# A change to a kernel

A Trainium2 kernel in raw Bass. Each change is traced through the code before it is run; then its result is given, and at the end why.

## The inputs

From the reference program:

~~~python
D_MODEL = 1024
BATCH = 1
SEQ = 256
DEPTH = 2
N_EVEN = (DEPTH + 1) // 2
N_ODD = DEPTH // 2
EPS = 1e-6
LRU_WIDTH = D_MODEL // 2
LRU_BLOCKS = 8
LRU_BLOCK = LRU_WIDTH // LRU_BLOCKS
CONV_W = 4
LRU_C = 8.0
FOX_HEADS = 8
FOX_HEAD_DIM = (D_MODEL // 2) // FOX_HEADS
FOX_WIDTH = FOX_HEADS * FOX_HEAD_DIM
Q_BLOCK = 128
EVEN_SPLITS = [LRU_WIDTH, 2 * LRU_WIDTH, 2 * LRU_WIDTH + FOX_WIDTH, 2 * LRU_WIDTH + 2 * FOX_WIDTH, 2 * LRU_WIDTH + 3 * FOX_WIDTH]
EVEN_IN = 2 * LRU_WIDTH + 3 * FOX_WIDTH + FOX_HEADS
GLA_HEADS = 4
GLA_DK = (D_MODEL // 2) // GLA_HEADS
GLA_DV = D_MODEL // GLA_HEADS
GLA_RANK = 16
GLA_TAU = 16.0
GLA_CHUNK = 64
GLA_KW = GLA_HEADS * GLA_DK
GLA_VW = GLA_HEADS * GLA_DV
ODD_SPLITS = [GLA_KW, 2 * GLA_KW, 2 * GLA_KW + GLA_VW, 2 * GLA_KW + 2 * GLA_VW]
ODD_IN = 2 * GLA_KW + 2 * GLA_VW + GLA_RANK
D_FF = 2816
N_EXPERTS = 8
TOP_K = 2
D_FF_EXPERT = 3584
N_MIXERS = 4
GROUP_W = D_MODEL // N_MIXERS
HEAD_DIM = 64
FFN_RESID = 0.5
SC_WIDTH = 3
def setup_inputs(seed=0):
    out = dict(first_inputs(seed))
    for name, value in second_inputs(seed + 1).items():
        if name != "x":
            out[name + "_2"] = value
    return out
def setup_inputs(seed=0):
    import zlib
    import numpy as np
    out = dict(_drawn_inputs(seed))
    spreads = {}
    factors = {'ev_ga_b': 8.0,
     'ev_gx_b': 8.0,
     'ev_f_b': 84.68,
     'od_gate_b': 8.159,
     'rk_k_a_2': 32.498,
     'od_head_norm': 2.757}
    for name, (base, spread) in spreads.items():
        noise = np.random.default_rng([zlib.crc32(name.encode()), seed]).standard_normal(out[name].shape)
        drawn = base * np.exp(spread * noise) if base else spread * noise
        out[name] = __import__('jax').numpy.asarray(drawn.astype(out[name].dtype))
    for name, factor in factors.items():
        out[name] = (out[name] * factor).astype(out[name].dtype)
    return out
~~~

## The kernel

This version passes the check below. Parts that the changes do not touch are left out, as marked.

~~~python
import math
from contextlib import ExitStack
import concourse.bass as bass
from concourse import mybir
F32 = mybir.dt.float32
F32R = mybir.dt.float32r
ALU = mybir.AluOpType
ACT = mybir.ActivationFunctionType
AX = mybir.AxisListType
P = 128
S = 256
TT = S // P
D = 1024
KT = D // P
# ... lines 15 to 18 left out
RING = 6
# ... lines 20 to 36 left out
MIX_ORDER = (2, 3, 0, 1, 6, 7, 4, 5)
# ... lines 38 to 45 left out
def build(nc, A, out):
    ctx = ExitStack()
    with ctx:
# ... lines 49 to 79 left out
        MOE = phase("moe", groups=NE * GROUPS, w1=A["od_exp_w1"][0], w3=A["od_exp_w3"][0], w2=A["od_exp_w2"][0])
        HY = []
        for l in range(2):
# ... lines 83 to 85 left out
            ou = phase("out", w=A["w_out_2"][l], order=MIX_ORDER)
# ... lines 87 to 91 left out
        for ph in plan:
# ... lines 93 to 97 left out
        WHI = sb("whi_ring", [P, RING, 1024], F32R)
        WLO = sb("wlo_ring", [P, RING, 1024], F32R)
        XHI_AT = -(-nc.sbuf_base // 32) * 32
        X2 = sb("x2", [P, KT, 2, S], F32R)
        XHI, XLO = X2[:, :, 0, :], X2[:, :, 1, :]
        H = sb("h", [P, TT, D])
        HID = sb("hid", [P, 2, S])
        HIDHI = sb("hidhi", [P, 2, S], F32R)
        HIDLO = sb("hidlo", [P, 2, S], F32R)
        SIL = sb("sil", [P, 2, S])
# ... lines 108 to 122 left out
        ARENA_AT = -(-nc.sbuf_base // 32) * 32
# ... lines 124 to 144 left out
        YB = [[BANK[4 + 2 * t + h] for h in range(2)] for t in range(TT)]
# ... lines 146 to 166 left out
        raw_full = [sem(f"raw_full{i}") for i in range(RING)]
# ... lines 168 to 257 left out
        def rounded(name, *dims):
            n = math.prod(dims)
            t_ = nc.alloc_sbuf_tensor_at(name, [P, *dims], F32R, offset=ARENA_AT + 4 * over[0])
# ... lines 261 to 329 left out
        def wait(eng, name, n):
            if not isinstance(n, int) or n > 0:
                eng.wait_ge(s[name], n)
        @block.sync
        def _(sp):
            def load(c_, slot, src):
                if not isinstance(c_, int) or c_ >= RING:
                    sp.wait_ge(s["lo_ready"], c_ - RING + 1)
                sp.dma_start(RAW[:, slot, :].rearrange("p (k n) -> p k n", k=src.shape[1]) if src.shape[1] * src.shape[2] == 1024
                             else RAW[:, slot, 0:src.shape[1] * src.shape[2]].rearrange("p (k n) -> p k n", k=src.shape[1]),
                             src).then_inc(raw_full[slot], 16)
# ... lines 341 to 347 left out
            for ph in plan:
                c0 = ph["c0"]
                if ph["kind"] == "proj":
                    for _, n, pieces in ph["units"]:
                        for i, x, k0, kn in pieces:
                            load(c0 + i, (c0 + i) % RING, columns(ph["w"][k0 * P:(k0 + kn) * P, :], x, n))
                elif ph["kind"] == "out":
                    for i, kt in enumerate(ph.get("order", range(KT))):
                        load(c0 + i, (c0 + i) % RING, rows(ph["w"], kt * P))
                elif ph["kind"] == "moe":
                    for G in range(N_GROUPS + 1):
                        e, g = divmod(G, GROUPS)
                        if G < N_GROUPS:
                            for a, w in enumerate((ph["w1"], ph["w3"])):
                                for j in range(4):
                                    c_ = m_chunk(G, 4 * a + j)
                                    src = w[e][2 * j * P:(2 * j + 2) * P, g * GW:(g + 1) * GW]
                                    load(c_, c_ % RING, src.rearrange("(k p) n -> p k n", p=P))
                        if G > 0:
                            e, g = divmod(G - 1, GROUPS)
                            for j in range(4):
                                c_ = m_chunk(G, (8 if G < N_GROUPS else 0) + j)
                                load(c_, c_ % RING, rows(ph["w2"][e], g * GW + j * P))
                else:
# ... lines 372 to 374 left out
                    def w13(e, j, c_, slot):
                        for w in (w1, w3):
                            load(c_, slot % RING, columns(w[e], j * P, P))
                            c_, slot = c_ + 1, slot + 1
                    w13(0, 0, c0, c0)
                    w13(0, 1, c0 + 2, c0 + 2)
                    load(c0 + 4, (c0 + 4) % RING, rows(w2, 0))
                    with sp.Fori(1, F // 2) as i:
                        b = c0 + 6 * i - 1
                        w13(0, 2 * i, b, c0 + 5)
                        load(b + 2, (c0 + 7) % RING, rows(w2, (2 * i - 1) * P))
                        w13(0, 2 * i + 1, b + 3, c0 + 8)
                        load(b + 5, (c0 + 10) % RING, rows(w2, (2 * i) * P))
                    load(c0 + 3 * F - 1, (c0 + 3 * F - 1) % RING, rows(w2, (F - 1) * P))
# ... lines 389 to 397 left out
        def _(pool):
# ... lines 399 to 448 left out
            for i, g in enumerate(gbc_list):
# ... lines 450 to 474 left out
        def row_bank(q, n, t):
            return BANK[2 + 2 * (q % 2) + t][:, 0:n] if n > 256 else BANK[q % 2][:, t * n:(t + 1) * n]
        def counter():
            n = {}
            def nxt(name, by=1):
# ... lines 480 to 485 stand in the diff
            return width.get(c_, 1024) if isinstance(c_, int) else 1024
        @block.tensor
        def _(pe):
            nxt = counter()
            mm = nc.tensor.matmul
            tr = nc.tensor.transpose
            def wslot(slot, k):
                return (WHI[:, slot, :].rearrange("p (k n) -> p k n", k=k),
                        WLO[:, slot, :].rearrange("p (k n) -> p k n", k=k))
            def x_wait(first, kt):
                if first:
                    pe.wait_ge(s["x_ready"], nxt("x_ready"))
            def unit(ph, u, lo=0, hi=KT, banks=None):
                row, n, pieces = ph["units"][u]
                q = ph["q0"] + u
                if lo == 0:
                    wait(pe, "bank_free", q if banks else q - 1)
                for i, _, k0, kn in pieces:
                    c_ = ph["c0"] + i
                    wh, wl = (w[:, c_ % RING, 0:kn * n].rearrange("p (k n) -> p k n", k=kn) for w in (WHI, WLO))
                    for kt in range(max(k0, lo), min(k0 + kn, hi)):
                        kk = kt - k0
                        if kk == 0:
                            wait(pe, "lo_ready", c_ + 1)
                        x_wait(u == 0, kt)
                        for t in range(TT if row else 1):
                            for a, (w, x) in enumerate(((wh, XHI), (wh, XLO), (wl, XHI))):
                                st, sp_ = (kt == 0 and a == 0), (kt == KT - 1 and a == 2)
                                if row:
                                    last = mm(banks[t] if banks else row_bank(q, n, t), x[:, kt, t * P:(t + 1) * P], w[:, kk, :],
                                              start=st and (n > 256 or t == 0), stop=sp_, skip_group_check=True)
# ... lines 517 to 519 left out
                        if kk == kn - 1:
                            last.then_inc(s["chunk_used"], 1)
            def up(c_, slot, q, qb, first, n):
                wait(pe, "bank_free", q - 1)
                for half in range(2):
                    wait(pe, "lo_ready", c_ + half + 1)
                    wh, wl = wslot((slot + half) % RING, KT)
                    bank = BANK[2 * qb + half]
                    def by_high(start, stop):
                        for kt in range(KT):
                            if first and half == 0:
                                pe.wait_ge(s["x_ready"], nxt("x_ready"))
                            mm_ = mm(bank[:, :], wh[:, kt, :], X2[:, kt, :, :].rearrange("p a n -> p (a n)"),
                                     start=(start and kt == 0), stop=(stop and kt == KT - 1), skip_group_check=True)
                        return mm_
                    def by_low(start, stop):
                        for kt in range(KT):
                            mm_ = mm(bank[:, 0:S], wl[:, kt, :], XHI[:, kt, :], start=(start and kt == 0),
                                     stop=(stop and kt == KT - 1), skip_group_check=True)
                        return mm_
                    if half == 0:
                        by_high(True, False)
                        by_low(False, True).then_inc(s["chunk_used"], 1)
                    else:
                        by_low(True, False)
                        by_high(False, True).then_inc(s["chunk_used"], 1)
            def down(c_, slot, t_, b, banks, start=False, stop=False):
                wait(pe, "lo_ready", c_ + 1)
                wait(pe, "hid_ready", t_ + 1)
                wh, wl = WHI[:, slot % RING, :], WLO[:, slot % RING, :]
                for t, pair in enumerate(banks):
                    for a, (x, w) in enumerate(((HIDHI, wh), (HIDHI, wl), (HIDLO, wh))):
# ... lines 552 to 560 stand in the diff
                c_, q, t_ = cs + 6 * m, qs + 2 * m, ts + 2 * m
# ... lines 562 to 575 stand in the diff
            def moe_dense():
                def up(c_, slot, prior):
                    if not (isinstance(prior, int) and prior == 0):
                        pe.wait_ge(s["m_hidlo"], 2 * prior)
                    for i in range(8):
                        pe.wait_ge(s["lo_ready"], c_ + i + 1)
                        wh, wl = halves(slot + i)
                        for kk in range(2):
                            kt = 2 * (i % 4) + kk
                            for t in range(TT):
                                ts = slice(t * P, (t + 1) * P)
                                for a, (x, w) in enumerate(((XHI, wh), (XHI, wl), (XLO, wh))):
                                    last = mm(BANK[2 * (i // 4) + t][:, :], x[:, kt, ts], w[:, kk, :],
                                              start=(kt == 0 and a == 0), stop=(kt == KT - 1 and a == 2))
                        last.then_inc(s["chunk_used"], 1)
                def down(c_, slot, start=False, stop=False):
                    for j in range(4):
                        pe.wait_ge(s["lo_ready"], c_ + j + 1)
                        wh, wl = WHI[:, (slot + j) % RING, :], WLO[:, (slot + j) % RING, :]
                        for t in range(TT):
                            for a, (x, w) in enumerate(((DHIDHI, wh), (DHIDHI, wl), (DHIDLO, wh))):
                                for h in range(2):
                                    last = mm(YB[t][h][:, :], x[:, t, j * P:(j + 1) * P], w[:, h * 512:(h + 1) * 512],
                                              start=(start and j == 0 and a == 0), stop=(stop and j == 3 and a == 2),
                                              skip_group_check=True)
                        last.then_inc(s["chunk_used"], 1)
# ... lines 602 to 612 left out
                for G in range(GROUPS):
                    up(m_chunk(G, 0), m_chunk(G, 0), G)
                    if G:
                        pe.wait_ge(s["m_hidlo"], 2 * G)
                        down(m_chunk(G, 8), m_chunk(G, 8), start=(G == 1))
                    turn_hidden(G)
                with pe.Fori(1, NE) as e:
                    for g in range(GROUPS):
                        slot = MOE["c0"] - 4 + 12 * g
                        c_ = slot + 12 * GROUPS * e
                        up(c_, slot, GROUPS * e + g)
                        down(c_ + 8, slot + 8)
                        turn_hidden(GROUPS * e + g)
                pe.wait_ge(s["m_hidlo"], 2 * N_GROUPS)
                down(m_chunk(N_GROUPS, 0), m_chunk(N_GROUPS, 0), stop=True)
            def moe_sparse():
# ... lines 629 to 643 left out
                def aux(G, half):
                    e, g = divmod(G, GROUPS)
                    u = 2 * (g - 1) + half
                    if g in (1, 2) and e == 0:
                        wait(pe, "aux_free", naux[0])
# ... lines 649 to 652 left out
                    elif g in (1, 2):
# ... lines 654 to 656 left out
                    elif g >= 3 and e % 2 == 1 and e < NE - 1:
# ... lines 658 to 663 left out
                def up_half(G, half):
# ... lines 665 to 667 left out
                    wait(pe, ("m_silu", "m_hid")[half], G - 1)
# ... lines 669 to 671 left out
                    for j in range(4):
# ... lines 673 to 676 left out
                        pe.wait_ge(s["lo_ready"], c_ + 1)
                        wh, wl = halves(c_)
                        for kk in range(2):
                            kt = 2 * j + kk
                            for a, (x, w) in enumerate(((xh, wh), (xh, wl), (xl, wh))):
                                last = mm(bank[:, :], x[:, kt, slots], w[:, kk, :],
                                          start=(kt == 0 and a == 0), stop=(kt == KT - 1 and a == 2))
                        last.then_inc(s["chunk_used"], 1)
                        if j == 1:
                            aux(G, half)
                def turn_hidden(G):
                    pe.wait_ge(s["m_hid"], G + 1)
                    wait(pe, "m_hidlo", G)
# ... lines 690 to 692 left out
                def down_group(G, first):
                    e, g = divmod(G, GROUPS)
                    pe.wait_ge(s["m_hidlo"], G + 1)
                    if g == 0:
                        wait(pe, "yel_ready", 2 * e)
                    for j in range(4):
                        c_ = first + j
                        pe.wait_ge(s["lo_ready"], c_ + 1)
                        wh, wl = WHI[:, c_ % RING, :], WLO[:, c_ % RING, :]
                        for a, (x, w) in enumerate(((HIDGHI, wh), (HIDGHI, wl), (HIDGLO, wh))):
# ... lines 703 to 706 left out
                        last.then_inc(s["chunk_used"], 1)
# ... lines 708 to 736 left out
            def turn_norm(after_experts=False):
# ... lines 738 to 740 left out
                for _ in range(2 if after_experts else 1):
                    pe.wait_ge(s["h_ready"], nxt("h_ready", 2) - 1)
                    keep_busy(bank, 5)
                    pe.wait_ge(s["ssq_ready"], nxt("ssq_ready", 2) - 1)
                    keep_busy(bank, 4)
                turn_tiles()
            def turn_tiles():
                for t in range(TT):
                    pe.wait_ge(s["diag_ready"], nxt("diag_ready"))
# ... lines 750 to 752 left out
            def even_mixer(pr, ou):
# ... lines 754 to 756 left out
                def turn_columns(first, last_):
                    for t in range(first, last_):
# ... lines 759 to 791 left out
                pe.wait_ge(s["sig_ready"], 8)
                turn_columns(1, 3)
                u(13)
                x_at = nxt("x_ready", KT) - KT
                def out_part(kt, t):
                    c_ = ou["c0"] + kt
# ... lines 798 to 812 stand in the diff
                    wait(pe, "logit_ready", v - 1)
                    wait(pe, "bank_free", pr["q0"] + 12 + 2 * (h // 2))
                    mm(BANK[2 + v % 2][:, 0:n], Q[o:o + 64, h // 2, t * P:(t + 1) * P], K[o:o + 64, h // 2, 0:n],
                       start=True, stop=False)
                    mm(BANK[2 + v % 2][:, 0:n], SEL[:, h, :], NCT[:, 0:n], start=False, stop=True)\
                        .then_inc(s["score_ready"], 1)
                def turn_probs(v):
                    t = v % 2
                    pe.wait_ge(s["prob_ready"], v + 1)
                    wait(pe, "probt_copied", v - 1 if v <= 8 else v)
# ... lines 823 to 848 left out
                for v in range(16):
                    if v < 8:
                        u(14 + v // 2, v % 2 * KT // 2, (v % 2 + 1) * KT // 2)
                    else:
# ... lines 853 to 856 left out
                        out_part((v - 8) % 4, (v - 8) // 4)
                    turn_probs(v)
                    if v + 2 < 16:
                        scores(v + 2)
                    if v:
                        values(v - 1)
# ... lines 863 to 871 stand in the diff
                    unit(pr, k, lo, hi, banks)
                u(0)
                u(1)
                pe.wait_ge(s["bank_free"], q0 + 1)
                pe.wait_ge(s["router_ready"], 32)
                for i in range(4):
# ... lines 878 to 897 left out
                def inside(h0):
                    for t in range(TT):
                        for h in (h0, h0 + 1):
                            mm(out_of(t, h), SCT[:, t, h * P:(h + 1) * P], OV[:, t, h * 256:(h + 1) * 256],
                               start=(h % 2 == 0), stop=True, skip_group_check=True)
# ... lines 903 to 909 left out
                def across(n):
                    t, o = n // 2, 64 * (n % 2)
                    pe.wait_ge(s["state_ready"], n)
                    for h in range(4):
                        last = mm(out_of(t, h)[o:o + 64, :], EB[:, h, n * 64:(n + 1) * 64], ST[:, h, :], start=False,
                                  stop=True, skip_group_check=True)
# ... lines 916 to 943 left out
                x_at = nxt("x_ready", KT) - KT
                for kt in range(KT):
                    c_ = ou["c0"] + kt
                    if kt == 2:
                        pe.wait_ge(s["og_ready"], 2)
                        turn_part(2)
# ... lines 950 to 964 stand in the diff
                    for a, (w, x) in enumerate(((0, XHI), (1, XHI), (0, XLO))):
                        last = mm(BANK[2][0:NE, 0:S], RTP[w][:, kt, :], x[:, kt, :],
                                  start=(kt == 0 and a == 0), stop=(kt == KT - 1 and a == 2))
                last.then_inc(s["score_ready"], 1)
                pe.wait_ge(s["logit_ready"], 17)
# ... lines 970 to 979 left out
            def hybrid(l, pr, ou):
# ... lines 981 to 1001 left out
                for j, (a, b) in enumerate(((0, 32), (32, 64), (64, 128))):
# ... lines 1003 to 1057 left out
                for lv in R(1, 6):
# ... lines 1059 to 1070 left out
                    for t in R(TT):
# ... lines 1072 to 1076 left out
                        elif lv == 1:
# ... lines 1078 to 1110 left out
                for i in R(2):
                    at_ = 2 * i * P
                    mm(BANK[6][:, at_:at_ + S].rearrange("p (a s) -> p a s", a=TT), pick[0:4, at_ + 64:at_ + 64 + P], both,
                       start=(i == 0), stop=False, skip_group_check=True)
                for t in R(TT):
                    for h in R(4):
                        o, i, _, hc = heads(h)
                        last = mm(BANK[6][o:o + 64, (2 * i + t) * P:(2 * i + t + 1) * P], VR[:, t, hc], WT[:, h, :],
                                  start=False, stop=True, skip_group_check=True)
# ... lines 1120 to 1128 left out
                for n in R(1, 3):
                    t, ts = chunk(n)
                    for h in R(4):
                        o, i, _, hc = heads(h)
                        last = mm(BANK[(4, 7)[n - 1]][o:o + 64, i * 64:(i + 1) * 64],
                                  UW[ts, t, h, 64:P], RB[ts, t, hc], start=True, stop=True)
                last.then_inc(s["phi_psi_mm"], 1)
                for h in R(4):
                    o, i, _, hc = heads(h)
                    for n in R(3):
                        t, ts = chunk(n)
                        dst = state_at(n, h)
                        mm(dst, RB[ts, t, hc], UW[ts, t, h, 0:64], start=(n < 2 and i == 0), stop=False,
                           skip_group_check=True)
                        last = mm(dst, RK[ts, t, hc], RV[ts, t, hc], start=False, stop=True, skip_group_check=True)
                last.then_inc(s["phi_psi_mm"], 1)
                u(18)
                def advance(n):
                    pe.wait_ge(s["state_in"], 4 * l + n + 1)
                    for h in R(4):
                        o, i, _, _ = heads(h)
                        last = mm(state_at(n, h), MT[o:o + 64, n - 1, i, :],
                                  STS[o:o + 64, n - 1, i, :], start=False, stop=True, skip_group_check=True)
# ... lines 1152 to 1165 left out
                for h in R(4):
                    o, i, hs, hc = heads(h)
                    for t in R(TT):
                        dst = BANK[3][o:o + 64, i * S + t * P:i * S + (t + 1) * P]
                        mm(dst, UW[:, t, h, 0:64], BR[:, t, hs], start=(i == 0 and t == 0), stop=False, skip_group_check=True)
                        mm(dst, RV[:, t, hc], KR[:, t, hs], start=False, stop=False, skip_group_check=True)
# ... lines 1172 to 1175 left out
                for n in R(1, 4):
                    for h in R(4):
                        o, i, _, _ = heads(h)
                        ts = slice(n * 64, (n + 1) * 64)
                        last = mm(BANK[3][o:o + 64, i * S + n * 64:i * S + (n + 1) * 64], STS[o:o + 64, n - 1, i, :],
                                  G[o:o + 64, i, ts], start=False, stop=True, skip_group_check=True)
# ... lines 1182 to 1188 left out
                for pos, kt in enumerate(MIX_ORDER):
                    c_ = ou["c0"] + pos
                    if pos == 0:
                        pe.wait_ge(s["uu_ready"], l + 1)
                    if pos == 2:
# ... lines 1194 to 1201 left out
                            last = mm(BANK[0][:, t * P:(t + 1) * P], ZR2[:, t:t + 1].broadcast_to([P, P]), IDENT[:, :],
                                      start=True, stop=True)
                        last.then_inc(s["z_mm"], 1)
                    if pos == 4:
                        pe.wait_ge(s["yr_ready"], l + 1)
# ... lines 1207 to 1221 stand in the diff
            tr(BANK[0][:, 0:KT], FIRST_ROWS, IDENT[0:KT, 0:KT]).then_inc(s["first_tp"], 1)
            pe.wait_ge(s["first_ready"], 1)
            keep_busy(3, 11)
            nxt("ssq_ready", 2)
            turn_tiles()
# ... lines 1227 to 1239 left out
            for l in range(2):
                f1, pr, ou, f2 = HY[l]
# ... lines 1242 to 1247 left out
                hybrid(l, pr, ou)
# ... lines 1249 to 1251 left out
        def _(act):
            nxt = counter()
# ... lines 1254 to 1256 left out
            def split_hi(c_, slot, n=1024):
                if isinstance(c_, int):
                    act.wait_ge(raw_full[slot], 16 * (c_ // RING + 1))
                    wait(act, "chunk_used", c_ - RING + 1)
                nc.scalar.copy(WHI[:, slot, 0:n], RAW[:, slot, 0:n]).then_inc(s["hi_ready"], 1)
            def ahead(c_, lead=LEAD, end=N_CHUNKS):
                while top[0] < min(c_ + lead + 1, end):
                    split_hi(top[0], top[0] % RING, words(top[0]))
# ... lines 1265 to 1267 left out
            def norm():
                for t in range(TT):
                    act.wait_ge(s["h_ready"], nxt("h_ready"))
                    mean_square(t)
            def mean_square(t):
                af(HN[:, t, :], H[:, t, :], ACT.Square, scale=D ** -0.5, accum_out=STAT[:, t:t + 1])\
                    .then_inc(s["ssq_ready"], 1)
                act.wait_ge(s["ssq_ready"], nxt("ssq_ready"))
                af(STAT[:, 34 + t:35 + t], STAT[:, t:t + 1], ACT.Sqrt, bias=EPS_COL).then_inc(s["root_of_ssq"], 1)
            def gain(name):
                for b in range(4):
                    act.wait_ge(s["tp_ready"], nxt("tp_ready"))
                    for j in range(2):
                        kt = 2 * b + j
                        af(XHI[:, kt, :], BANK[4 + b][:, j * S:(j + 1) * S], ACT.Copy, scale=col(name, kt))\
                            .then_inc(s["xhi_ready"], 1)
            def ffn(ph, m=0, T=None, n=S):
                T = T or ph["tiles"]
                cs, qs = ph["c0"], ph["q0"]
                def split(k, m_):
                    if isinstance(m_, int) and cs + k + 6 * m_ >= N_CHUNKS:
                        return
                    act.wait_ge(raw_full[(cs + k) % RING], 16 * ((cs + k) // RING + 1) + 16 * m_)
                    act.wait_ge(s["chunk_used"], cs + k - RING + 1 + 6 * m_)
                    split_hi(None, (cs + k) % RING)
                def silu(t_, m_):
                    b, n_ = (qs + t_) % 2, ph["t0"] + t_ + 1 + 2 * m_
                    act.wait_ge(s["gate_ready"], n_)
                    af(SIL[:, b, 0:n], GATE[:, b, 0:n], ACT.Silu).then_inc(s["silu_ready"], 1)
                def gate_lo(t_, m_):
                    b = (qs + t_) % 2
                    act.wait_ge(s["chunk_used"], cs + (3 * t_ if t_ else 1) + 6 * m_)
                    nc.scalar.copy(GATE_LO[:, b, :], BANK[2 * b][:, S:2 * S]).then_inc(s["gate_lo"], 1)
                def up_lo(t_, m_):
                    b = (qs + t_) % 2
                    act.wait_ge(s["chunk_used"], cs + (3 * t_ + 1 if t_ else 2) + 6 * m_)
                    nc.scalar.copy(UP_LO[:, b, :], BANK[2 * b + 1][:, S:2 * S]).then_inc(s["up_lo"], 1)
                    silu(t_, m_)
# ... lines 1306 to 1314 left out
                with act.Fori(0, T // 2 - 2) as i:
# ... lines 1316 to 1321 left out
                for j in (T - 2, T - 1):
# ... lines 1323 to 1327 left out
                split(3 * T + 2, m)
                top[0] = min(cs + 3 * ph["tiles"] + LEAD, N_CHUNKS)
                load_root()
            def moe_dense():
                def silus(n, used):
                    act.wait_ge(s["chunk_used"], used)
# ... lines 1334 to 1342 left out
                for b in range(4):
                    act.wait_ge(s["m_tp"], b + 1)
                    for j in range(2):
                        kt = 2 * b + j
                        af(XHI[:, kt, :], BANK[4 + b][:, j * S:(j + 1) * S], ACT.Copy, scale=col("norm_ffn1", kt))\
# ... lines 1348 to 1355 left out
                with act.Fori(1, NE) as e:
                    for g in range(GROUPS):
                        first = MOE["c0"] - 4 + 12 * g
                        n = GROUPS * e + g
                        for i in range(12):
                            c_ = first + i + LEAD
                            act.wait_ge(raw_full[c_ % RING], 16 * (c_ // RING + 1) + 16 * (12 * GROUPS // RING) * e)
                            act.wait_ge(s["chunk_used"], c_ - RING + 1 + 12 * GROUPS * e)
                            split_hi(None, c_ % RING)
                            if i == 7:
                                silus(n, first + 8 + 12 * GROUPS * e)
# ... lines 1367 to 1370 left out
            def moe_sparse():
                naux = [0]
                def aux(G, half):
# ... lines 1374 to 1381 left out
                    elif g >= 3 and e % 2 == 1 and e < NE - 1:
# ... lines 1383 to 1391 left out
                def group(G, i):
                    if i == 1:
                        aux(G, 0)
                    if i == 3:
                        act.wait_ge(s["chunk_used"], m_chunk(G, 3) + 1)
                        wait(act, "m_hid", G)
# ... lines 1398 to 1402 left out
                def expert_out(e, used):
                    act.wait_ge(s["chunk_used"], used)
# ... lines 1405 to 1414 left out
                        ahead(m_chunk(G, i), LEAD, end)
                        group(G, i)
                    if G and G % GROUPS == 0:
                        expert_out(G // GROUPS - 1, m_chunk(G, 11) + 1)
                hidden_hi(N_GROUPS - 1)
                for i in range(4):
# ... lines 1421 to 1435 stand in the diff
                    af(STAT[:, 18 + t:19 + t], STAT[:, 8 + t:9 + t], ACT.Sqrt).then_inc(s["root_of_y"], 1)
            def even_mixer(pr, ou):
                c0, q0, oc = pr["c0"], pr["q0"], ou["c0"]
                def evict(u, dst, func, scale=1.0):
                    act.wait_ge(s["chunk_used"], c0 + u + 4)
# ... lines 1441 to 1444 left out
                act.wait_ge(s["chunk_used"], c0 + 5)
# ... lines 1446 to 1479 left out
                def hi(kt, src):
                    nc.scalar.copy(XHI[:, kt, :], src).then_inc(s["evhi_ready"], 1)
                def copy(v):
                    t = v % 2
                    act.wait_ge(s["probt_ready"], v + 1)
                    wait(act, "pv_ready", v - 1)
# ... lines 1486 to 1488 left out
                def exps(v):
                    n = (v % 2 + 1) * P
                    act.wait_ge(s["logit_ready"], v + 1)
                    wait(act, "probt_ready", v - 1)
# ... lines 1493 to 1496 left out
                for v in range(16):
# ... lines 1498 to 1510 left out
                    if v == 7:
                        act.wait_ge(s["chunk_used"], c0 + 21)
# ... lines 1513 to 1533 left out
            def odd_mixer(pr, ou):
                c0, q0, oc = pr["c0"], pr["q0"], ou["c0"]
                def evict(u, dst):
                    act.wait_ge(s["chunk_used"], c0 + u + 1)
                    act.wait_ge(s["bank_free"], q0 + u)
                    nc.scalar.copy(dst, BANK[(q0 + u) % 2][:, 0:S]).then_inc(s["bank_free"], 1)
                def evict_rows(u, banks, dst, func=ACT.Copy):
                    act.wait_ge(s["chunk_used"], c0 + 4 * u - 23)
                    act.wait_ge(s["bank_free"], q0 + u)
                    o = (u - 9) % 2 * 512
                    for t in range(TT):
                        last = af(dst[:, t, o:o + 512], banks[t], func)
# ... lines 1546 to 1605 left out
            def gain_part(name, b):
                act.wait_ge(s["tp_ready"], nxt("tp_ready"))
# ... lines 1608 to 1619 left out
            def hybrid(l, pr, ou):
# ... lines 1621 to 1624 left out
                def evict(u, dst, func=ACT.Copy):
                    act.wait_ge(s["chunk_used"], last_of(u) + 1)
# ... lines 1627 to 1675 left out
                for lv in R(1, 6):
# ... lines 1677 to 1680 left out
                    if lv == 3:
                        act.wait_ge(s["chunk_used"], last_of(11) + 1)
# ... lines 1683 to 1700 left out
                def hi(kt, n, src):
                    nc.scalar.copy(XHI[:, kt:kt + n, :], src).then_inc(s["mixhi_ready"], 1)
                act.wait_ge(s["chunk_used"], last_of(19) + 1)
# ... lines 1704 to 1751 left out
            for l in range(2):
                f1, pr, ou, f2 = HY[l]
# ... lines 1754 to 1766 left out
        def _(dve):
            nxt = counter()
# ... lines 1769 to 1775 left out
            def split_lo(slot, n=1024):
                V_.tensor_tensor(WLO[:, slot, 0:n], RAW[:, slot, 0:n], WHI[:, slot, 0:n].bitcast(F32), ALU.subtract)\
                    .then_inc(s["lo_ready"], 1)
# ... lines 1779 to 1809 left out
            def norm(keep=False):
                for t in range(TT):
                    dve.wait_ge(s["ssq_ready"], nxt("ssq_ready"))
                    link(V_.tensor_scalar(STAT[:, 36 + t:37 + t], STAT[:, t:t + 1], EPS, None, ALU.add))
                    dve.wait_ge(s["root_of_ssq"], nxt("root_of_ssq"))
# ... lines 1815 to 1818 left out
            def gain(name):
                for b in range(4):
                    dve.wait_ge(s["xhi_ready"], nxt("xhi_ready", 2))
# ... lines 1822 to 1826 left out
            def ffn(ph, m=0, T=None, n=S):
                T = T or ph["tiles"]
                cs, qs, ts = ph["c0"], ph["q0"], ph["t0"]
                def split(k, m_):
                    if isinstance(m_, int) and cs + k + 6 * m_ >= N_CHUNKS:
                        return
                    dve.wait_ge(s["hi_ready"], cs + k + 1 + 6 * m_)
                    split_lo((cs + k) % RING)
                def gate(j, m_):
                    qb, t_ = (qs + j) % 2, ts + j + 2 * m_
                    dve.wait_ge(s["gate_lo"], t_ + 1)
                    V_.tensor_tensor(GATE[:, qb, :], GATE_LO[:, qb, :], BANK[2 * qb][:, 0:S], ALU.add)\
                        .then_inc(s["gate_ready"], 1)
                def hidden(j, m_):
                    qb, b, t_ = (qs + j) % 2, (ts + j) % 2, ts + j + 2 * m_
                    dve.wait_ge(s["up_lo"], t_ + 1)
                    V_.tensor_tensor(UP[:, qb, :], UP_LO[:, qb, :], BANK[2 * qb + 1][:, 0:S], ALU.add)\
                        .then_inc(s["bank_free"], 1)
                    dve.wait_ge(s["bank_free"], qs + j + 1 + 2 * m_)
                    dve.wait_ge(s["silu_ready"], t_ + 1)
                    V_.tensor_tensor(HID[:, b, 0:n], SIL[:, qb, 0:n], UP[:, qb, 0:n], ALU.mult)\
                        .then_inc(s["hid_made"], 1)
                    dve.wait_ge(s["hid_made"], t_ + 1)
                    V_.tensor_copy(HIDHI[:, b, 0:n], HID[:, b, 0:n]).then_inc(s["hidhi_made"], 1)
                    dve.wait_ge(s["hidhi_made"], t_ + 1)
                    V_.tensor_tensor(HIDLO[:, b, 0:n], HID[:, b, 0:n], HIDHI[:, b, 0:n].bitcast(F32), ALU.subtract)\
                        .then_inc(s["hid_ready"], 1)
# ... lines 1854 to 1862 left out
                with dve.Fori(0, T // 2 - 2) as i:
# ... lines 1864 to 1869 left out
                for j in (T - 2, T - 1):
# ... lines 1871 to 1875 left out
                split(3 * T + 2, m)
                top[0] = min(cs + 3 * ph["tiles"] + LEAD, N_CHUNKS)
            def moe_dense():
# ... lines 1879 to 1888 left out
                for kt in range(KT):
                    dve.wait_ge(s["xgh_ready"], 2 * (kt // 2) + 2)
                    V_.scalar_tensor_tensor(XLO[:, kt, :], BANK[4 + kt // 2][:, (kt % 2) * S:(kt % 2 + 1) * S],
                                            col("norm_ffn1", kt), XHI[:, kt, :].bitcast(F32), ALU.mult, ALU.subtract)\
# ... lines 1893 to 1900 left out
                with dve.Fori(1, NE) as e:
                    for g in range(GROUPS):
                        first = MOE["c0"] - 4 + 12 * g
                        n = GROUPS * e + g
                        for i in range(12):
                            c_ = first + i + LEAD
                            dve.wait_ge(s["hi_ready"], c_ + 1 + 12 * GROUPS * e)
                            split_lo(c_ % RING)
# ... lines 1909 to 1915 left out
            def moe_sparse():
# ... lines 1917 to 1925 left out
                def aux(G, half):
# ... lines 1927 to 1933 left out
                    elif g >= 3 and e % 2 == 1 and e < NE - 1:
# ... lines 1935 to 1944 left out
                def group(G, i):
# ... lines 1946 to 1951 left out
                    if i == 7:
                        dve.wait_ge(s["m_silu"], G + 1)
                        dve.wait_ge(s["chunk_used"], m_chunk(G, 7) + 1)
# ... lines 1955 to 1970 left out
                for i in range(4):
                    ahead(m_chunk(N_GROUPS, i), LEAD, end)
                expert_out(NE - 1)
                for t in range(TT):
                    for h in range(2):
# ... lines 1976 to 1984 stand in the diff
                for t in range(TT):
                    y_wait(ph, t)
                    V_.tensor_tensor(H[:, t, :], H[:, t, :], YT[t], ALU.add).then_inc(s["h_ready"], 1)
            ngbc = [0]
            def gains_wait():
                i = ngbc[0]
                dve.wait_ge(gbc_full[i % 2], 16 * (i // 2 + 1))
                ngbc[0] += 1
                return i % 2
# ... lines 1994 to 2001 stand in the diff
                        V_.tensor_tensor(HN[:, t, hs], YB[t][h][:, :], GBC[:, gi, hs], ALU.mult)                            .then_inc(s["y_gained"], 1)
                    dve.wait_ge(s["y_ssq"], nxt("y_ssq"))
                    V_.tensor_scalar(STAT[:, 8 + t:9 + t], STAT[:, 4 + t:5 + t], STAT[:, 6 + t:7 + t], EPS,
                                     ALU.add, ALU.add).then_inc(s["y_mean"], 1)
                mark("gbc_used")
                for t in range(TT):
                    dve.wait_ge(s["root_of_y"], nxt("root_of_y"))
                    y, c_ = inverse_root(STAT[:, 18 + t:19 + t], 8 + t, 0.5 * resid, 1.5 * resid)
                    link(V_.tensor_tensor(STAT[:, 16 + t:17 + t], y, c_, ALU.mult))
                    dve.wait_ge(s["y_gained"], nxt("y_gained", 2))
# ... lines 2012 to 2025 left out
            def even_mixer(pr, ou):
                c0, q0, oc = pr["c0"], pr["q0"], ou["c0"]
                def evict(u, dst):
                    ahead(c0 + u + 3)
                    dve.wait_ge(s["chunk_used"], c0 + u + 4)
# ... lines 2031 to 2033 left out
                dve.wait_ge(s["chunk_used"], c0 + 1)
# ... lines 2035 to 2094 left out
                def logits(v):
# ... lines 2096 to 2098 left out
                    wait(dve, "prob_ready", v - 1)
# ... lines 2100 to 2111 left out
                def lo(kt, src):
                    dve.wait_ge(s["evhi_ready"], kt + 1)
                    V_.tensor_tensor(XLO[:, kt, :], src, XHI[:, kt, :].bitcast(F32), ALU.subtract)\
# ... lines 2115 to 2159 left out
            def odd_mixer(pr, ou):
                c0, q0, oc = pr["c0"], pr["q0"], ou["c0"]
                ahead(c0)
                dve.wait_ge(s["chunk_used"], c0 + 1)
# ... lines 2164 to 2208 left out
                for n in range(3):
                    dve.wait_ge(s["upd_ready"], n + 1)
                    wait(dve, "state_ready", n)
# ... lines 2212 to 2252 left out
            def gain_part(name, b):
                dve.wait_ge(s["xhi_ready"], nxt("xhi_ready", 2))
# ... lines 2255 to 2321 left out
            def hybrid(l, pr, ou):
# ... lines 2323 to 2326 left out
                def used(u):
                    dve.wait_ge(s["chunk_used"], last_of(u) + 1)
# ... lines 2329 to 2601 left out
            for t in range(TT):
                dve.wait_ge(s["ssq_ready"], nxt("ssq_ready"))
                link(V_.tensor_scalar(STAT[:, 36 + t:37 + t], STAT[:, t:t + 1], EPS, None, ALU.add))
                dve.wait_ge(s["root_of_ssq"], nxt("root_of_ssq"))
# ... lines 2606 to 2611 left out
            for l in range(2):
                f1, pr, ou, f2 = HY[l]
# ... lines 2614 to 2653 left out
~~~

## The check

Each version is built for the chip and then run in the instruction-level simulator with its race detector on. The run must end, and the outputs must be finite and agree with the reference within bounds. A version can fail by a data race, a semaphore race, a deadlock, NaN or inf, wrong values, a read of memory that it has not written, or a refusal by the build. The simulator fills memory that was never written with NaN and refuses most reads of bytes that still belong to an earlier tile.

## Change 1, to the kernel above

~~~diff
--- before.py
+++ after.py
@@ -480,6 +480,8 @@
                 n[name] = n.get(name, 0) + by
                 return n[name]
             return nxt
+        def y_half(ph, t, h):
+            return 3 * ph["y"] - 2 + 2 * t + h
         def last_chunk(ph):
             return ph["c0"] + {"out": KT, "ffn": 3 * ph.get("tiles", 0), "moe": 12 * N_GROUPS}[ph["kind"]] - 1
         def words(c_):
@@ -552,9 +554,37 @@
                         for h in range(2):
                             last = mm(pair[h][:, :], x[:, b, t * P:(t + 1) * P], w[:, h * 512:(h + 1) * 512],
                                       start=(start and a == 0), stop=(stop and a == 2), skip_group_check=True)
-                    if stop and t < TT - 1:
+                last.then_inc(s["chunk_used"], 1)
+            def down_half(slot, b, t, h, stop=False):
+                wh, wl = WHI[:, slot % RING, :], WLO[:, slot % RING, :]
+                for a, (x, w) in enumerate(((HIDHI, wh), (HIDHI, wl), (HIDLO, wh))):
+                    last = mm(YB[t][h][:, :], x[:, b, t * P:(t + 1) * P], w[:, h * 512:(h + 1) * 512],
+                              start=False, stop=(stop and a == 2), skip_group_check=True)
+                return last
+            def last_downs(c_, slot, t_, b):
+                wait(pe, "lo_ready", c_)
+                wait(pe, "hid_ready", t_)
+                down_half(slot - 1, 1 - b, 0, 0)
+                down_half(slot - 1, 1 - b, 0, 1)
+                down_half(slot - 1, 1 - b, 1, 1)
+                wait(pe, "lo_ready", c_ + 1)
+                wait(pe, "hid_ready", t_ + 1)
+                down_half(slot, b, 0, 0, stop=True).then_inc(s["y_ready"], 1)
+                down_half(slot, b, 0, 1, stop=True).then_inc(s["y_ready"], 1)
+                down_half(slot - 1, 1 - b, 1, 0).then_inc(s["chunk_used"], 1)
+                down_half(slot, b, 1, 0, stop=True).then_inc(s["y_ready"], 1)
+                down_half(slot, b, 1, 1, stop=True).then_inc(s["chunk_used"], 1)
+            def out_row(c_, kt, t, first=False, closing=False):
+                wh, wl = WHI[:, c_ % RING, :], WLO[:, c_ % RING, :]
+                terms = ((XHI, wh), (XHI, wl), (XLO, wh))
+                for i in range(6):
+                    a, h = (i % 3, i // 3) if closing else (i // 2, i % 2)
+                    x, w = terms[a]
+                    last = mm(YB[t][h][:, :], x[:, kt, t * P:(t + 1) * P], w[:, h * 512:(h + 1) * 512],
+                              start=(first and a == 0), stop=(closing and a == 2), skip_group_check=True)
+                    if closing and a == 2 and (t, h) != (TT - 1, 1):
                         last.then_inc(s["y_ready"], 1)
-                last.then_inc(s["chunk_used"], 1)
+                return last
             def ffn(ph, m=0, T=None, first=True, n=S, banks=YB, start=True):
                 T = T or ph["tiles"]
                 cs, qs, ts = ph["c0"], ph["q0"], ph["t0"]
@@ -562,14 +592,17 @@
                 up(c_, cs, q, qs % 2, first, n)
                 up(c_ + 2, cs + 2, q + 1, (qs + 1) % 2, False, n)
                 down(c_ + 4, cs + 4, t_, ts % 2, banks, start=start)
-                with pe.Fori(0, T // 2 - 1) as i:
+                with pe.Fori(0, T // 2 - 2) as i:
                     c_, q, t_ = cs + 6 * m + 6 * i, qs + 2 * m + 2 * i, ts + 2 * m + 2 * i
                     up(c_ + 5, cs + 5, q + 2, qs % 2, False, n)
                     down(c_ + 7, cs + 7, t_ + 1, (ts + 1) % 2, banks)
                     up(c_ + 8, cs + 8, q + 3, (qs + 1) % 2, False, n)
                     down(c_ + 10, cs + 10, t_ + 2, ts % 2, banks)
-                c_, t_ = cs + 6 * m, ts + 2 * m
-                down(c_ + 3 * T - 1, cs + 3 * T - 1, t_ + T - 1, (ts + T - 1) % 2, banks, stop=True)
+                c_, q, t_ = cs + 6 * m + 3 * T, qs + 2 * m + T, ts + 2 * m + T
+                up(c_ - 7, cs + 3 * T - 7, q - 2, (qs + T) % 2, False, n)
+                down(c_ - 5, cs + 3 * T - 5, t_ - 3, (ts + T - 3) % 2, banks)
+                up(c_ - 4, cs + 3 * T - 4, q - 1, (qs + T - 1) % 2, False, n)
+                last_downs(c_ - 1, cs + 3 * T - 1, t_ - 1, (ts + T - 1) % 2)
             def halves(c_):
                 return (WHI[:, c_ % RING, :].rearrange("p (k n) -> p k n", k=2),
                         WLO[:, c_ % RING, :].rearrange("p (k n) -> p k n", k=2))
@@ -798,15 +831,9 @@
                     if t == 0:
                         wait(pe, "lo_ready", c_ + 1)
                         pe.wait_ge(s["x_ready"], x_at + kt + 1)
-                    wh, wl = WHI[:, c_ % RING, :], WLO[:, c_ % RING, :]
-                    for a, (x, w) in enumerate(((XHI, wh), (XHI, wl), (XLO, wh))):
-                        for h in range(2):
-                            last = mm(YB[t][h][:, :], x[:, kt, t * P:(t + 1) * P], w[:, h * 512:(h + 1) * 512],
-                                      start=(kt == 0 and a == 0), stop=(kt == KT - 1 and a == 2))
+                    last = out_row(c_, kt, t, first=(kt == 0), closing=(kt == KT - 1))
                     if t == TT - 1:
                         last.then_inc(s["chunk_used"], 1)
-                    elif kt == KT - 1:
-                        last.then_inc(s["y_ready"], 1)
                 def scores(v):
                     h, t = v // 2, v % 2
                     o, n = 64 * (h % 2), (t + 1) * P
@@ -863,9 +890,8 @@
                 out_part(4, 0)
                 values(15)
                 out_part(4, 1)
-                for kt in range(5, KT):
-                    for t in range(TT):
-                        out_part(kt, t)
+                for kt, t in ((5, 0), (5, 1), (6, 0), (7, 0), (6, 1), (7, 1)):
+                    out_part(kt, t)
             def odd_mixer(pr, ou):
                 q0 = pr["q0"]
                 def u(k, lo=0, hi=KT, banks=None):
@@ -950,15 +976,11 @@
                         turn_part(3)
                     wait(pe, "lo_ready", c_ + 1)
                     pe.wait_ge(s["x_ready"], x_at + kt + 1)
-                    wh, wl = WHI[:, c_ % RING, :], WLO[:, c_ % RING, :]
-                    for t in range(TT):
-                        for a, (x, w) in enumerate(((XHI, wh), (XHI, wl), (XLO, wh))):
-                            for h in range(2):
-                                last = mm(YB[t][h][:, :], x[:, kt, t * P:(t + 1) * P], w[:, h * 512:(h + 1) * 512],
-                                          start=(kt == 0 and a == 0), stop=(kt == KT - 1 and a == 2))
-                        if kt == KT - 1 and t < TT - 1:
-                            last.then_inc(s["y_ready"], 1)
-                    last.then_inc(s["chunk_used"], 1)
+                    last = out_row(c_, kt, 0, first=(kt == 0), closing=(kt == KT - 1))
+                    if kt < KT - 2:
+                        out_row(c_, kt, 1, first=(kt == 0)).then_inc(s["chunk_used"], 1)
+                out_row(ou["c0"] + KT - 2, KT - 2, 1).then_inc(s["chunk_used"], 1)
+                out_row(ou["c0"] + KT - 1, KT - 1, 1, closing=True).then_inc(s["chunk_used"], 1)
             def router():
                 for kt in range(KT):
                     pe.wait_ge(s["x_ready"], nxt("x_ready"))
@@ -1207,15 +1229,8 @@
                         spread(BANK[2], YR8).then_inc(s["yn_mm"], 1)
                     wait(pe, "lo_ready", c_ + 1)
                     pe.wait_ge(s["mix_ready"], 5 * l + (1, 1, 2, 2, 3, 3, 4, 5)[pos])
-                    wh, wl = WHI[:, c_ % RING, :], WLO[:, c_ % RING, :]
                     for t in R(TT):
-                        for a, (x, w) in enumerate(((XHI, wh), (XHI, wl), (XLO, wh))):
-                            for h in R(2):
-                                last = mm(YB[t][h][:, :], x[:, kt, t * P:(t + 1) * P], w[:, h * 512:(h + 1) * 512],
-                                          start=(pos == 0 and a == 0), stop=(pos == KT - 1 and a == 2),
-                                          skip_group_check=True)
-                        if pos == KT - 1 and t < TT - 1:
-                            last.then_inc(s["y_ready"], 1)
+                        last = out_row(c_, kt, t, first=(pos == 0), closing=(pos == KT - 1))
                     last.then_inc(s["chunk_used"], 1)
             pe.wait_ge(s["ident_ready"], 1)
             pe.wait_ge(first_loaded, 16)
@@ -1421,15 +1436,18 @@
                     ahead(m_chunk(N_GROUPS, i), LEAD, end)
                 expert_out(NE - 1, m_chunk(N_GROUPS, 3) + 1)
             def post(ph):
+                ssq = nxt("y_ssq", 4)
                 for t in range(TT):
-                    if t < TT - 1:
-                        act.wait_ge(s["y_ready"], ph["y"])
-                    else:
-                        act.wait_ge(s["chunk_used"], last_chunk(ph) + 1)
                     for h in range(2):
+                        if (t, h) != (TT - 1, 1):
+                            act.wait_ge(s["y_ready"], y_half(ph, t, h))
+                        else:
+                            act.wait_ge(s["chunk_used"], last_chunk(ph) + 1)
                         if h:
                             act.wait_ge(s["y_gained"], nxt("y_gained", 2) - 1)
-                        af(XLO[:, 4 * t + 2 * h:4 * t + 2 * h + 2, :], YB[t][h][:, :].rearrange("p (a b) -> p a b", a=2),
+                        if t:
+                            act.wait_ge(s["y_ssq"], ssq - 3 + h)
+                        af((SIL, HID)[h][:, :, :].rearrange("p a b -> p (a b)"), YB[t][h][:, :],
                            ACT.Square, scale=D ** -0.5, accum_out=STAT[:, 4 + 2 * h + t:5 + 2 * h + t])                            .then_inc(s["y_ssq"], 1)
                 for t in range(TT):
                     act.wait_ge(s["y_mean"], nxt("y_mean"))
@@ -1976,9 +1994,9 @@
                         dve.wait_ge(s["last_comb"], 2 * t + h + 1)
                         last = add_expert(BANK[2 * t + h], NE - 1, t, h)
                     last.then_inc(s["h_ready"], 1)
-            def y_wait(ph, t):
-                if ph["kind"] != "moe" and t < TT - 1:
-                    dve.wait_ge(s["y_ready"], ph["y"])
+            def y_wait(ph, t, h=1):
+                if ph["kind"] != "moe" and (t, h) != (TT - 1, 1):
+                    dve.wait_ge(s["y_ready"], y_half(ph, t, h))
                 else:
                     dve.wait_ge(s["chunk_used"], last_chunk(ph) + 1)
             def residual(ph):
@@ -1994,8 +2012,8 @@
             def post(ph, resid):
                 gi = gains_wait()
                 for t in range(TT):
-                    y_wait(ph, t)
                     for h in (1, 0):
+                        y_wait(ph, t, h)
                         if h == 0:
                             dve.wait_ge(s["y_ssq"], nxt("y_ssq"))
                         hs = slice(h * 512, (h + 1) * 512)
~~~

### Trace

**Step 1. Hunks in order.**
- Helper `y_half`: thresholds 3y-2+2t+h on `y_ready`.
- PE `down`: loses its `y_ready` increment. New `down_half`, `last_downs` and `out_row` touch `YB` (banks 4 to 7), `WHI`/`WLO`, `HIDHI`/`HIDLO`, `XHI`/`XLO`, `y_ready` and `chunk_used`.
- PE `ffn`: the loop loses one trip, the last two tiles are unrolled, and `last_downs` closes.
- Even mixer: `out_part` uses `out_row`; final order (5,0),(5,1),(6,0),(7,0),(6,1),(7,1).
- Odd mixer: t=1 of rows 6 and 7 moves after the loop. Hybrid: uses `out_row`.
- ACT `post`: waits per half; scratch moves from `XLO` to `SIL`/`HID`; new `y_ssq` waits for t=1.
- DVE `y_wait` and `post`: waits per half.

**Step 2. Does `y_ready` reach the new thresholds, in the right order?** For y=1 they are (0,0)→1, (0,1)→2, (1,0)→3. In `out_row` with `closing`, `a, h = (i % 3, i // 3)`: i=0..2 finish h=0 and i=3..5 finish h=1. The increment stands at a==2 unless (t,h)=(1,1). So t=0 gives 1 and 2, and t=1 gives 3. `last_downs` increments after (0,0), (0,1), (1,0), the same order. Each producing phase adds three, so y=2 starts at 4. The lines numbering `ph["y"]` are left out; the old wait `ph["y"]` with one increment per phase fixes it as a count from 1. Matmuls complete in program order, as the Trainium skill's TensorE page states, so each value names its half.

**Step 3. Are loop and tail complete?** With T=22, `Fori(0, 9)` covers i=0..8. The last trip uses chunks 53, 54 (up), 55 (down), 56, 57 (up), 58 (down), and downs tiles 17 and 18. In the tail, c_ is cs+66: up at 59, down at 61 with tile 19, up at 62. `last_downs` gets chunk 65 and slot cs+65. SP's order puts w2 of tile 20 at 64 and of tile 21 at 65, so `slot - 1` is tile 20's weights and `1 - b` its hidden buffer. The tail slots are congruent mod 6 to the loop's (59 with 5, 62 with 8). `up(..., q - 2, (qs + T) % 2)` is tile 20, an even offset, so its bank pair is right. All four halves get both tiles, three terms each. The count closes.

**Step 4. Can the late `chunk_used` for chunk 64 deadlock?** PE waits `hid_ready` for tile 21 before it releases chunk 64. Does tile 21 need that release? ACT's `gate_lo` waits for cs+3·21=cs+63, chunk 62 used; `up_lo` waits for cs+64, chunk 63 used. Both come from the `up` before `last_downs`. The farthest split, `split(3 * T + 2, m)`, waits for cs+68-5=cs+63. Nothing asks for cs+65. SP's loads wait on `lo_ready` only. No cycle.

**Step 5. Can DVE overwrite hidden values still to be read?** Tile 21 writes buffer b while PE still reads 1-b for tile 20. Buffer b was last read by tile 19's down (chunk 61), before the `chunk_used` that `gate_lo` of tile 21 awaited; `gate_lo`, `gate_ready`, `silu_ready` and `hid_made` carry it to DVE. Next-phase writes come after DVE waited on the last `chunk_used`.

**Step 6. Mixer order and the ring.** In the even mixer (7,0) now precedes (6,1), which releases row 6. Could row 7's weights or x need row 6's release? Splitting chunk oc+7 requires oc+2 as a count, long passed. The end of `ffn` splits up to 3T+2 and then sets `top` to 3T+LEAD, so LEAD is 3. Even `ahead(oc + 7)` reaches oc+10 and waits for oc+5, chunk oc+4 used. Row 6 is not needed. The odd mixer has the same distance. Its producers of x for rows 6 and 7 are partly left out. Releases stay in order 6, 7, after the last read of each slot.

**Step 7. Flags and banks.** `start=(first and a == 0)` fires once per bank, with a=0 visited first for both halves; four halves lie in four banks, so no start clears another half's bits. ACT reads (0,0) after 3y-2 while PE writes only the other banks. (1,1) of tile 20 is issued early, and the final (1,1) starts after (1,0), also a separate bank. ACT and DVE meet in none: DVE takes h=1 first and takes h=0 after `y_ssq`; ACT takes h=0 first and h=1 after `y_gained`. For t=1, DVE's h=1 waits on the last chunk.

**Step 8. New scratch `SIL` and `HID`.** Shape: `[P, 2, S]` flattens to 512, matching a `YB` half; fp32 SBUF output from a PSUM input is legal for ScalarE. Is DVE done with them? DVE's last read of `SIL` makes `HID`, and its last read of `HID` makes `HIDLO`, which increments `hid_ready`. PE waits `hid_ready` at t_+1 before the first `y_ready`, and ACT waits on `y_ready`. Ordered in the ffn, and any later out phase is farther on. Other uses of these names in left-out mixer lines cannot be checked.

**Step 9. Reuse inside and after `post`.** `nxt("y_ssq", 4)` gives 4 first: t=1, h=0 waits for 1, the earlier `SIL` write; h=1 waits for 2, the earlier `HID` write. DVE's `nxt("y_ssq")` takes four per `post` as well, so both counters agree. Before the next silu, ACT has waited `y_mean`, which DVE raises after y_ssq 4; before the next `HID` write, DVE has waited all four itself. `XLO` loses a writer, and ACT and DVE still wait on the last `chunk_used` before new x.

**Step 10. `residual`.** `y_wait(ph, t)` takes h=1: t=0 waits for 3y-1, which covers both halves; t=1 waits for the last chunk. The moe branch is unchanged.

**Step 11. Other callers of `ffn`.** `last_downs` ignores `banks` and always writes `YB`. The calls are left out, so whether one passes other banks or a partial T is open; the printed ACT and DVE tails assume one full run.

**Step 12. Weighing.** No fault was found. The riskiest new access is ACT's write into `HID` while PE still finishes row 1; `wait(pe, "hid_ready", t_ + 1)` before the first `y_ready` closes it. The remaining doubt is in unseen calls and unseen uses of `SIL` and `HID`. The forecast is a pass.

Verdict before the run: it passes the check (chance of passing: 86 in 100).

### Result

The version passed the check. It also gave the right result on a Trainium2 chip.

## Why change 1 passed

A near version failed with a data race:

~~~text
RaceCondition: Single-core race (core 0)
WRITE(x2) without proper synchronization with prior op READ(x2) which is PE instruction #8806, but this WRITE is only synchronized with PE instructions through #8803.
Prior Instruction I-13763 :  PE Matmult out=[dt.float32@bank_set+3584:[[4096, 128], [1, 512]]] in=[dt.float32r@whi_ring_set+512:[[6144, 128], [1, 512]], dt.float32r@x2_set+2944:[[4096, 128], [1, 128]]] start_tensor_calc=False stop_tensor_calc=True tile_size=(128, 128) tile_position=(0, 0)  update:S[chunk_used]++1
[cut]
~~~

From that version to this one:

~~~diff
--- before.py
+++ after.py
@@ -1437,4 +1437,5 @@
                 expert_out(NE - 1, m_chunk(N_GROUPS, 3) + 1)
             def post(ph):
+                ssq = nxt("y_ssq", 4)
                 for t in range(TT):
                     for h in range(2):
@@ -1445,5 +1446,7 @@
                         if h:
                             act.wait_ge(s["y_gained"], nxt("y_gained", 2) - 1)
-                        af(XLO[:, 4 * t + 2 * h:4 * t + 2 * h + 2, :], YB[t][h][:, :].rearrange("p (a b) -> p a b", a=2),
+                        if t:
+                            act.wait_ge(s["y_ssq"], ssq - 3 + h)
+                        af((SIL, HID)[h][:, :, :].rearrange("p a b -> p (a b)"), YB[t][h][:, :],
                            ACT.Square, scale=D ** -0.5, accum_out=STAT[:, 4 + 2 * h + t:5 + 2 * h + t])                            .then_inc(s["y_ssq"], 1)
                 for t in range(TT):
~~~

The easiest place to break is ACT's `Square` in `post`. It now starts per half, on `y_ready`, while PE is still multiplying the remaining halves, so its scratch must be memory those matmuls no longer read.

The near version wrote the scratch into `XLO`. At t=1, h=0 that is `XLO` rows 4 and 5. The message's matmul reads `x2_set+2944` = 5·512 + 256 + 128, which is `XLO` row 5, columns 128 on. It writes `bank_set+3584` = 7·512, `YB[1][1]`, and increments `chunk_used`: the closing matmul of (1,1). Row 5 is last in `MIX_ORDER`, so this is likely the hybrid `out_row`. The write was ordered only through #8803. That is three matmuls earlier, the last of (1,0), whose `y_ready` ACT awaited.

The passing line writes `(SIL, HID)[h]`. The matmuls of `last_downs` and `out_row` read `HIDHI`, `HIDLO`, `XHI` and `XLO` beside the weights, not these two. After an ffn, `wait(pe, "hid_ready", t_ + 1)` puts DVE's last reads of them before the first `y_ready`. `act.wait_ge(s["y_ssq"], ssq - 3 + h)` orders their reuse at t=1.

The deciding rule, from the message and code: a semaphore orders a writer only after the work up to its increment. In the original, one `y_ready` per phase followed all of t=0, and t=1 waited on `last_chunk(ph) + 1`.

The trace in hindsight. The forecast was right. Steps 8 and 9 decided it: they find the last readers of `SIL` and `HID` and the order of reuse. Step 9 notes that "`XLO` loses a writer" but never says that the old scratch would meet PE's reads for (1,1), which is what the near version shows.

Step 4: "Nothing asks for cs+65" is too wide. Splitting chunk cs+70 waits for `c_ - RING + 1` = cs+65. That is past the phase's last split, cs+68, so the no-cycle finding stands.

Step 2's numbering of `ph["y"]`, step 6's LEAD of 3 and step 11's `ffn` calls rest on left-out lines. On the paths that the run executed, the pass settles these and the doubt about unseen uses of `SIL` and `HID`.

To carry over. When a consumer is released earlier, per half instead of per phase, check its scratch output as well as its input: the producer's remaining matmuls may still read the buffer used as scratch.
